# A change to a kernel

A Trainium2 kernel in Tile for eight cores. Each change is traced through the code before it is run; then its result is given, and at the end why.

## The inputs

From the reference program:

~~~python
D_MODEL = 1024
BATCH = 1
SEQ = 256
DEPTH = 1
A_HEAD_DIM = 64
A_HEADS = D_MODEL // A_HEAD_DIM
A_GROUP_SIZE = 4
A_KV_HEADS = A_HEADS // A_GROUP_SIZE
A_WIDTH = A_HEADS * A_HEAD_DIM
A_KV_WIDTH = A_KV_HEADS * A_HEAD_DIM
CMP_BLOCK = 32
CMP_STRIDE = 16
SEL_BLOCK = 64
N_SELECT = 16
WINDOW = 512
Q_BLOCK = 128
FORCE_SCORE = 1.0e4
POOL_WINDOWS = (2, 4, 8, 16)
B_WIDTH = D_MODEL
POOL_GROUP = B_WIDTH // len(POOL_WINDOWS)
HG_EXPAND = 128
C_WIDTH = D_MODEL
HG_HEADS = C_WIDTH // HG_EXPAND
HG_VDIM = C_WIDTH // HG_HEADS
HG_CHUNK = 64
N_BRANCH = 3
BRANCH_WIDTH = D_MODEL
NORM_EPS = 1e-6
SPLIT_SIZES = (
    A_WIDTH,
    A_KV_WIDTH, A_KV_WIDTH,
    A_KV_WIDTH, A_KV_WIDTH,
    A_KV_WIDTH, A_KV_WIDTH,
    3 * A_HEADS,
    A_WIDTH,
    B_WIDTH, B_WIDTH,
    C_WIDTH, C_WIDTH, C_WIDTH, C_WIDTH,
    N_BRANCH * D_MODEL,
)
SPLIT_POINTS = tuple(int(v) for v in np.cumsum(SPLIT_SIZES)[:-1])
N_IN = int(sum(SPLIT_SIZES))
_drawn_inputs = setup_float32
def setup_float32(seed: int = 0) -> dict:
    key = jax.random.key(0)
    ks = jax.random.split(key, 14)
    def nrm(k, shape, s):
        return jax.random.normal(k, shape, jnp.float32) * s
    return {
        'x': nrm(ks[0], (BATCH, SEQ, D_MODEL), 1.0),
        'pre_norm': 1.0 + nrm(ks[1], (DEPTH, D_MODEL), 0.05),
        'w_in': nrm(ks[2], (DEPTH, D_MODEL, N_IN), D_MODEL ** -0.5),
        'cmp_pe_k': nrm(ks[3], (DEPTH, CMP_BLOCK, A_HEAD_DIM), 0.1),
        'cmp_pe_v': nrm(ks[4], (DEPTH, CMP_BLOCK, A_HEAD_DIM), 0.1),
        'cmp_w_k': nrm(ks[5], (DEPTH, CMP_BLOCK, A_HEAD_DIM, A_HEAD_DIM), (CMP_BLOCK * A_HEAD_DIM) ** -0.5),
        'cmp_w_v': nrm(ks[6], (DEPTH, CMP_BLOCK, A_HEAD_DIM, A_HEAD_DIM), (CMP_BLOCK * A_HEAD_DIM) ** -0.5),
        'pool_w': nrm(ks[7], (DEPTH, len(POOL_WINDOWS), POOL_GROUP, POOL_GROUP), POOL_GROUP ** -0.5),
        'pool_scale': 1.0 + nrm(ks[8], (DEPTH, B_WIDTH), 0.1),
        'hgrn_lb_logits': nrm(ks[9], (DEPTH, C_WIDTH), 1.0),
        'hgrn_norm': 1.0 + nrm(ks[10], (DEPTH, C_WIDTH), 0.05),
        'w_branch': nrm(ks[11], (DEPTH, N_BRANCH, BRANCH_WIDTH, D_MODEL), BRANCH_WIDTH ** -0.5),
        'w_out': nrm(ks[12], (DEPTH, D_MODEL, D_MODEL), D_MODEL ** -0.5),
        'post_norm': 1.0 + nrm(ks[13], (DEPTH, D_MODEL), 0.05),
    }
def setup_float32(seed=0):
    import zlib
    import numpy as np
    out = dict(_drawn_inputs(seed))
    spreads = {}
    factors = {}
    for name, (base, spread) in spreads.items():
        noise = np.random.default_rng([zlib.crc32(name.encode()), seed]).standard_normal(out[name].shape)
        drawn = base * np.exp(spread * noise) if base else spread * noise
        out[name] = __import__('jax').numpy.asarray(drawn.astype(out[name].dtype))
    for name, factor in factors.items():
        out[name] = (out[name] * factor).astype(out[name].dtype)
    return out
def setup_inputs():
    return {k: jnp.asarray(v).astype(jnp.bfloat16) for k, v in setup_float32(0).items()}
~~~

## The kernel

This version passes the check below. Lines that stand in the diff are not repeated here, as marked.

~~~python
from contextlib import ExitStack
import numpy as np
import ml_dtypes
from concourse import mybir
import concourse.bass as bass
BF = mybir.dt.bfloat16
F32 = mybir.dt.float32
ET = mybir.EngineType
AF = mybir.ActivationFunctionType
OP = mybir.AluOpType
AX = mybir.AxisListType
NEG = -1.0e30
GROUP = [list(range(8))]
bf = ml_dtypes.bfloat16
COL_Q, COL_KV, COL_GATE, COL_SA = 0, 1024, 2560, 2608
COL_BV, COL_BS, COL_CQ, COL_CF, COL_CI, COL_CS, COL_MG = 3632, 4656, 5680, 6704, 7728, 8752, 9776
LEVELS = [64, 32, 16, 8, 4, 2, 1]
def input_shard_spec():
    return {}
def _attn_consts():
    q = np.arange(128)
    mq = np.where(q[None, :] > q[:, None], NEG, 0.0)
    c = np.arange(32)
    mc = np.zeros((128, 2, 32))
    for t in range(2):
        tok = t * 128 + q
        ok = (c[None, :] < 15) & (16 * c[None, :] + 31 <= tok[:, None])
# ... lines 28 to 40 stand in the diff
    secs = [(s > t)]
    for h in LEVELS:
        b = 2 * h
        same = (s // b) == (t // b)
        right = (t % b) >= h
        m = same & np.where(right, ((s % b) >= h) & (s <= t), ((s % b) < h) & (s > t))
        secs.append(m)
    secs.append(s <= t)
    e = np.concatenate(secs, axis=1)
    am = []
    for h in LEVELS:
        b = 2 * h
        tr = np.array([x for x in range(128) if x % b >= h])[None, :]
        am.append(((s // b) == (tr // b)) & ((s % b) < h))
    return np.concatenate([e] + am, axis=1).astype(np.float32).astype(bf)
def kernel(tc, ins, outs):
    nc = tc.nc
    V, S, G, T, Y = nc.vector, nc.scalar, nc.gpsimd, nc.tensor, nc.sync
    st = ExitStack()
    with st:
# ... lines 61 to 74 stand in the diff
        wv = ins["w_in"][0].rearrange("(k p) n -> p k n", p=128)
        ident = sb([128, 128], BF, "ident")
        sm0 = sb([128, 128], BF, "sm0")
        sm1 = sb([128, 128], BF, "sm1")
        G.memset(sm0[:], 0.0)
        G.memset(sm1[:], 0.0)
        pgain = sb([128, 128], BF, "pgain")
        ac = sb([128, 192], BF, "ac")
# ... lines 83 to 93 stand in the diff
        wb = sb([128, 3, 8, 128], BF, "wb")
        wo = sb([128, 8, 128], BF, "wo")
        pad = sb([128, 64], BF, "pad")
        def w_in(out, col, n):
            return lambda: Y.dma_start(out=out, in_=wv[:, :, col:col + n])
        def plain(out, in_):
            return lambda: Y.dma_start(out=out, in_=in_)
        st.enter_context(tc.manual_schedule(engines={ET.SP}))
        for arm in tc.SwitchCoreId([ET.SP], n=128):
            rank = arm.logical % 8
            g = rank // 2
            loads = [
                plain(x[:, 0], xv[:, 0]),
                plain(sm0[32:40, :], ins["pre_norm"][0].rearrange("(k p) -> k p", p=128)),
# ... lines 108 to 147 stand in the diff
            loads.append(plain(wo[:], ins["w_out"][0].rearrange("(j p) d -> p j d", p=128)[:, :, cs]))
            loads.append(plain(pgain[:], ins["post_norm"][0:1, cs].broadcast_to([128, 128])))
            for f in loads:
                f()
        mhalf = sb([128, 256], F32, "mhalf")
        wz = sb([128, 512], BF, "wz")
        def rsqrt(out, in_, scale, eps, eng=G):
            eng.tensor_scalar(out, in_, scale, eps, OP.mult, OP.add)
            G.tensor_tensor(out, out, mhalf[:, 0:out.shape[-1]], OP.pow)
        ss = sb([128, 2], F32, "ss")
        junk = sb([128, 2, 1024], BF, "junk")
        rs = sb([128, 2], F32, "rs")
        dg = sb([128, 2, 128], BF, "dg")
        hT = sb([128, 8, 256], BF, "hT")
        gain = sb([128, 8], F32, "gain")
        cols = sb([128, 128], BF, "cols")
        ALL = {ET.Activation, ET.PE, ET.DVE, ET.Pool}
        st.enter_context(tc.manual_schedule(engines=ALL))
        V.memset(wz[:], 0.0)
        G.memset(mhalf[:], -0.5)
        eps = sb([128, 1], F32, "eps")
        G.memset(eps[:], 1e-6)
        tick, tock = sb([128, 32], F32, "tick"), sb([128, 32], F32, "tock")
        def level(n):
            for i in range(n):
                V.memset(tick[:, i:i + 1], 0.0)
                G.tensor_copy(tock[:, i:i + 1], tick[:, i:i + 1])
        def role_x(table):
            S.preload_act_table_set(table)
            p = ps()
            for i in range(8):
                T.matmul(p[:], wz[:, 0:128], wz[:], start=True, stop=True)
            for a in range(2):
                S.activation(junk[:, a], x[:, a], AF.Square, accum_out=ss[:, a:a + 1])
                rsqrt(rs[:, a:a + 1], ss[:, a:a + 1], 1.0 / 1024, 1e-6)
            p = ps(BF)
            T.transpose(p[:, 0:128], sm0[:], ident[:])
            V.tensor_copy(gain[:], p[:, 32:40])
            for a in range(2):
                V.tensor_scalar(dg[:, a], ident[:], rs[:, a:a + 1], None, OP.mult)
                for i in range(2):
                    p = ps()
                    for k in range(4):
                        kk = 4 * i + k
                        T.matmul(p[:, k * 128:(k + 1) * 128], x[:, a, kk * 128:(kk + 1) * 128], dg[:, a], start=True, stop=True)
                    pv = p[:].rearrange("p (k t) -> p k t", k=4)
                    ho = hT[:, 4 * i:4 * i + 4, a * 128:(a + 1) * 128]
                    if i == 0:
                        V.tensor_tensor(ho, pv, gain[:, 0:4].unsqueeze(2).broadcast_to([128, 4, 128]), OP.mult)
                    else:
                        V.tensor_scalar(ho[:, 0], pv[:, 0], gain[:, 4:5], None, OP.mult)
# ... lines 199 to 205 stand in the diff
                T.matmul(out, w(k), hT[:, k, :], start=(k == 0), stop=(k == 7))
        def projM(out, w, a):
            for k in range(8):
                T.matmul(out, hT[:, k, a * 128:(a + 1) * 128], w(k), start=(k == 0), stop=(k == 7))
        def small_cols():
            p = ps(BF)
            T.transpose(p[:, 0:128], sm1[:], ident[:])
            V.tensor_copy(cols[:], p[:, 0:128])
# ... lines 214 to 236 stand in the diff
            G.memset(ckp[:], 0.0)
            xk = sb([128, 16, 16], BF, "xk")
# ... lines 239 to 244 stand in the diff
            G.memset(cvb[:], 0.0)
            for h in range(4):
                G.memset(cvb[h * 32:(h + 1) * 32, h, 64:65], 1.0)
            p = ps()
            projT(p[:, 0:256], lambda k: wkk[:, k, :])
            for i in range(2):
                V.tensor_copy(kz[0:64, i, 0, :], p[i * 64:(i + 1) * 64, 0:256])
                S.copy(kz[64:128, i, 1, :], p[i * 64:(i + 1) * 64, 0:256])
            qT = sb([128, 2, 256], BF, "qT")
            for c in range(2):
                p = ps()
                projT(p[:, 0:256], lambda k: wq[:, k, c * 128:(c + 1) * 128])
                (V.tensor_copy, S.copy)[c](qT[:, c, :], p[:, 0:256])
# ... lines 258 to 331 stand in the diff
            for a in range(2):
                pv = p[:, a * 128:(a + 1) * 128]
                for c in range(2):
                    T.matmul(pv, qT[:, c, a * 128:(a + 1) * 128], ckp[:, c].rearrange("p h c -> p (h c)"), start=(c == 0), stop=False)
                T.matmul(pv.rearrange("p (h c) -> p h c", h=4), ident[:], m_c[:, a].unsqueeze(1).broadcast_to([128, 4, 32]), start=False, stop=True)
            mc = sb([128, 8], F32, "mc")
            pv = p[:, 0:256].rearrange("p (g c) -> p g c", c=32)
            V.tensor_reduce(mc[:], pv, AX.X, OP.max)
            V.tensor_scalar(mc[:], mc[:], -1.0e29, None, OP.max)
            sc = sb([128, 8, 32], F32, "sc")
# ... lines 342 to 355 stand in the diff
                projM(pgt[:, a * 12:(a + 1) * 12], lambda k: wvg[:, k, 128:140], a)
            S.activation(tg[:].rearrange("p a n -> p (a n)"), pgt[:, 0:24], AF.Tanh, scale=0.5)
# ... lines 358 to 363 stand in the diff
            def mix_p(a):
                for c in range(2):
                    p = ps()
                    pv = p[:, 0:390].rearrange("p (y h d) -> p y h d", y=3, h=2)
                    pvs[a, c] = pv
                    T.matmul(pv[:, 0], pTc[:, a * 128:(a + 1) * 128], cvb[:, 2 * c:2 * c + 2, :], start=True, stop=True)
                    for i in range(2):
                        for hp in range(2):
                            for kt in range(a + 1):
                                T.matmul(pv[:, 1 + i, hp], pT[a][:, kt, i, 2 * c + hp, :], vaug[:, kt, i, :], start=(kt == 0), stop=(kt == a))
            def mix_w(a):
                dens = [sb([128, 3, 2], F32, f"den{a}{c}") for c in range(2)]
                for c in range(2):
                    V.tensor_scalar(dens[c][:], pvs[a, c][:, :, :, 64], 1.0e-30, None, OP.max)
                for c in range(2):
                    V.reciprocal(dens[c][:], dens[c][:])
                for c in range(2):
                    V.tensor_tensor(dens[c][:], dens[c][:], tgv[:, a, :, 2 * c:2 * c + 2], OP.mult)
                for c in range(2):
                    ow = sb([128, 3, 128], BF, f"ow{a}{c}")
                    V.tensor_tensor(
                        ow[:].rearrange("p y (h d) -> p y h d", h=2), pvs[a, c][:, :, :, 0:64],
                        dens[c][:].unsqueeze(3).broadcast_to([128, 3, 2, 64]), OP.mult)
                    ows[a, c] = ow
            def mix_t(a):
                po = ps()
                for c in range(2):
                    for y in range(3):
                        T.matmul(po[:, c * 128:(c + 1) * 128], ows[a, c][:, y, :], ident[:], start=(y == 0), stop=(y == 2))
                V.tensor_tensor(o_ac[a][:], po[:, 0:256].rearrange("p (c t) -> p c t", c=2), ga[:, :, a * 128:(a + 1) * 128], OP.mult)
            mix_p(0)
# ... lines 395 to 409 stand in the diff
            kk = sb([128, 2, 256], BF, "kk")
            kT = sb([128, 2, 256], BF, "ckT")
            t1 = sb([128, 2, 256], F32, "t1")
            sp = sb([128, 2, 256], F32, "sp")
            e = sb([128, 2, 2, 8, 128], BF, "e")
            zs = []
            for a in range(2):
                z = ps()
                projM(z[:, 0:256], lambda k: wcf[:, k, :], a)
                S.activation(t1[:, a], z[:, 0:256], AF.Abs)
                S.activation(t1[:, a], t1[:, a], AF.Exp, scale=-1.0)
                S.activation(t1[:, a], t1[:, a], AF.Ln, bias=1.0)
                V.scalar_tensor_tensor(lf[:, a], z[:, 0:256], 0.0, t1[:, a], OP.min, OP.subtract)
                V.scalar_tensor_tensor(sp[:, a], z[:, 0:256], 0.0, t1[:, a], OP.max, OP.add)
            qT = sb([128, 2, 256], BF, "cqT")
            vv = sb([128, 2, 256], BF, "cv")
            def proj_q(c):
                p = ps()
                projT(p[:, 0:256], lambda k: wcq[:, k, c * 128:(c + 1) * 128])
                V.tensor_copy(qT[:, c, :], p[:, 0:256])
            def proj_v(a, copy=V.tensor_copy):
                p = ps()
                projM(p[:, 0:256], lambda k: wci[:, k, :], a)
                copy(vv[:, a, :], p[:, 0:256])
            def decay(a):
                for h in range(2):
                    for i in range(2):
                        p = ps()
                        T.matmul(p[:], lf[:, a, h * 128:(h + 1) * 128], lv[:, a * 128 + i * 512:a * 128 + (i + 1) * 512], start=True, stop=True)
                        S.activation(e[:, h, a, 4 * i:4 * i + 4, :].rearrange("p l t -> p (l t)"), p[:], AF.Exp)
            def keys(a, copy=V.tensor_copy):
                p = ps(BF)
                for h in range(2):
                    T.transpose(p[:, h * 128:(h + 1) * 128], kk[:, a, h * 128:(h + 1) * 128], ident[:])
                copy(kT[:, :, a * 128:(a + 1) * 128], p[:, 0:256].rearrange("p (h t) -> p h t", h=2))
            hn = sb([128, 2], F32, "hn")
            kt = sb([128, 2, 2, 8, 128], BF, "kt")
            qt = sb([128, 2, 2, 8, 128], BF, "qt")
            am = sb([128, 2, 2, 448], BF, "am")
# ... lines 449 to 460 stand in the diff
                    sec = l + 1 - b
                    rhs = qt[:, h, b, sec, :].rearrange("p (n two m) -> p n two m", two=2, m=n)[:, :, 1, :]
                    T.matmul(p[:, l * 64:(l + 1) * 64].rearrange("p (n m) -> p n m", m=n), kt[:, h, b, sec, :], rhs, start=True, stop=True)
# ... lines 464 to 473 stand in the diff
                pos[b, h] = po
                o = po[:, 0:128]
                vb = vv[:, b, h * 128:(h + 1) * 128]
                T.matmul(o, vb, ad[:, h, b, :], start=True, stop=False)
                if b == 1:
                    T.matmul(o, vv[:, 0, h * 128:(h + 1) * 128], ad[:, h, 2, :], start=False, stop=False)
                for l, n in enumerate(LEVELS):
                    ov = o.rearrange("p (n two m) -> p n two m", two=2, m=n)[:, :, 1, :]
                    T.matmul(ov, vb, am[:, h, b, l * 64:(l + 1) * 64].rearrange("p (n m) -> p n m", m=n), start=False, stop=(l == 6))
                sq = sb([128, 128], BF, f"sq{h}{b}")
                S.activation(sq[:], o, AF.Square)
                V.scalar_tensor_tensor(on[:, b, h, :], o, hn[:, h:h + 1], gcc[:, h, b * 128:(b + 1) * 128], OP.mult, OP.mult)
                return sq
            rt = sb([128, 2, 2], F32, "rt")
            dr = sb([128, 2, 2, 128], BF, "dr")
            def norm_s(b, sqs):
                pn = ps()
                for h in range(2):
                    T.matmul(pn[:, h:h + 1], sqs[h][:], ones[:, 0:1], start=True, stop=True)
                rsqrt(rt[:, b], pn[:, 0:2], 1.0, 128e-6, V)
                for h in range(2):
                    V.tensor_scalar(dr[:, b, h], ident[:], rt[:, b, h:h + 1], None, OP.mult)
            def norm_t(b):
                pn = ps()
                T.matmul(pn[:, 0:256], ones[:], dr[:, b].rearrange("p h t -> p (h t)"), start=True, stop=True)
                V.tensor_tensor(o_ac[b][:], on[:, b], pn[:, 0:256].rearrange("p (h t) -> p h t", h=2), OP.mult)
            proj_q(0)
            decay(0)
            proj_q(1)
            for a in range(2):
                S.activation(kk[:, a], sp[:, a], AF.Exp, scale=-1.0)
            proj_v(0)
            keys(0)
            decayed(0, 0)
            decayed(0, 1)
            decay(1)
            proj_v(1, S.copy)
            keys(1, S.copy)
            S.preload_act_table_set("exp_and_others")
            V.tensor_scalar(hn[:], cols[:, 96:98], 0.5 * 128 ** 0.5, None, OP.mult)
            attend(0, 0)
# ... lines 515 to 551 stand in the diff
        for arm in tc.SwitchCoreId([ET.PE, ET.DVE, ET.Activation, ET.Pool], n=128, alike=(2, 4, 8, 16, 32, 64)):
            if arm.logical % 2 == 0:
# ... lines 554 to 564 stand in the diff
        acc = sb([128, 3, 256], F32, "acc")
        mg = [sb([128, 128], BF, f"mg{a}") for a in range(2)]
        ob = [sb([128, 130], BF, f"ob{a}") for a in range(2)]
        pss = sb([128, 2], F32, "pss")
        fs = sb([128, 2], F32, "fs")
        ov = outs[0][0].rearrange("(a p) d -> p a d", p=128)
        def y(n, rhs, a0, a1):
            p = ps()
            for j in range(8):
                T.matmul(p[:, a0:a1], wb[:, n, j, :], rhs(j), start=(j == 0), stop=(j == 7))
            V.scalar_tensor_tensor(acc[:, n, a0:a1], sg[:, n, a0:a1], 1.0, p[:, a0:a1], OP.add, OP.mult)
        with tc.collective(replica_groups=GROUP, shared_outs=[ev_b[:], *(t[:] for t in (*ev, *em, *eo))], sems=7) as cc:
            def gather(i, dst, src):
                n = cc.remote_dma_broadcast_einops(dst, src, remote_sem=cc.sems[i], repeat="R p f -> S p R f")
# ... lines 579 to 584 stand in the diff
                V.tensor_tensor(mg[a][:], acc[:, 0, t], acc[:, 2, t], OP.add)
                gather(3 + a, em[a][:], mg[a][:])
            def out(a):
                po = ps()
                for j in range(8):
                    T.matmul(po[:, 0:128], em[a][:, j, :], wo[:, j, :], start=(j == 0), stop=(j == 7))
                S.activation(junk[:, a, 0:128], po[:, 0:128], AF.Square, accum_out=pss[:, a:a + 1])
                V.tensor_tensor(ob[a][:, 0:128], po[:, 0:128], pg2[:], OP.mult)
                V.tensor_copy(ob[a][:, 128:129], pss[:, a:a + 1])
                V.tensor_tensor(ob[a][:, 129:130], pss[:, a:a + 1], ob[a][:, 128:129], OP.subtract)
                gather(5 + a, eo[a][:], ob[a][:])
            def final(a):
                V.tensor_reduce(fs[:, a:a + 1], eo[a][:, :, 128:130], AX.XY, OP.add)
                S.activation(fs[:, a:a + 1], fs[:, a:a + 1], AF.Ln, scale=0.25 / 1024, bias=eps[:])
                S.activation(fs[:, a:a + 1], fs[:, a:a + 1], AF.Exp, scale=-0.5)
                fin = sb([128, 1024], BF, f"fin{a}")
                V.tensor_scalar(fin[:].rearrange("p (r e) -> p r e", r=8), eo[a][:, :, 0:128], fs[:, a:a + 1], None, OP.mult)
                for h in range(2):
                    c = slice(h * 512, (h + 1) * 512)
                    V.tensor_tensor(fin[:, c], fin[:, c], x[:, a, c], OP.add)
                    Y.dma_start(out=ov[:, a, c], in_=fin[:, c])
            gather(0, ev_b[:], o_b[:].rearrange("p a b -> p (a b)"))
            gather(1, ev[0][:], o_ac[0][:].rearrange("p a b -> p (a b)"))
# ... lines 608 to 614 stand in the diff
            out(1)
            final(0)
            final(1)
~~~

## The check

Each version is built for the chip and then run in the instruction-level simulator with its race detector on. The run must end, and the outputs must be finite and agree with the reference within bounds. A version can fail by a data race, a semaphore race, a deadlock, NaN or inf, wrong values, a read of memory that it has not written, or a refusal by the build. The simulator fills memory that was never written with NaN and refuses most reads of bytes that still belong to an earlier tile. Tile gives a tile its slot at its first write; tiles of one tag take their slots in the order in which the code first writes them, while other ready work may be reordered; a deadlock over slots is found when the kernel is built. The race detector takes semaphore waits and drains, with what follows from them, as order. Queue order serves between TensorE's matmuls and transposes, except in the row-tile case below; on another engine it does not order a compute instruction's write after an earlier compute instruction's read, whatever the distance. It also counts as data races, when nothing orders them, two engines on one PSUM bank and 32-partition quadrant, reads included; two matmuls from different row tiles of one tiling mode into one bank and quadrant; and two Pool instructions in which different Q7 cores both read or both write the same 16 partitions, the cores being counted from each operand's start partition. A wait on an engine's compute instruction covers its earlier compute instructions. Most reads of SBUF or PSUM bytes last written under another tensor's name are refused, padding included.

## Change 1, to the kernel above

~~~diff
--- before.py
+++ after.py
@@ -28,13 +28,15 @@
         mc[:, t, :] = np.where(ok, 0.0, NEG)
     return np.concatenate([mq, mc.reshape(128, 64)], axis=1).astype(bf)
 def _pool_consts():
-    out = np.zeros((4, 128, 2, 256))
     s = np.arange(256)[:, None]
     t = np.arange(256)[None, :]
+    own, prev = np.zeros((4, 2, 128, 128)), np.zeros((4, 2, 16, 128))
     for g, w in enumerate((2, 4, 8, 16)):
         m = ((s <= t) & (s > t - w)) / np.minimum(t + 1, w) - (s == t)
-        out[g] = m.reshape(2, 128, 256).transpose(1, 0, 2)
-    return out.reshape(512, 512).astype(bf)
+        for a in range(2):
+            own[g, a] = m[a * 128:(a + 1) * 128, a * 128:(a + 1) * 128]
+        prev[g, 1] = m[112:128, 128:256]
+    return own.reshape(1024, 128).astype(bf), prev.reshape(128, 128).astype(bf)
 def _level_masks():
     s = np.arange(128)[:, None]
     t = np.arange(128)[None, :]
@@ -61,14 +63,17 @@
         st.enter_context(nc.allow_low_precision("bf16 operands"))
         st.enter_context(nc.allow_non_contiguous_dma("small strided loads"))
         P1 = st.enter_context(tc.sbuf_pool(name="sb", bufs=1))
-        PS = st.enter_context(tc.psum_pool(name="ps", bufs=8))
-        def ps(dt=F32):
-            return PS.tile([128, 512 if dt == F32 else 1024], dt, name="ps", tag="ps")
+        PS = [st.enter_context(tc.psum_pool(name=f"ps{i}", bufs=4)) for i in range(2)]
+        turn_of = [0]
+        def ps(dt=F32, k=None):
+            if k is None:
+                k = turn_of[0] = 1 - turn_of[0]
+            return PS[k].tile([128, 512 if dt == F32 else 1024], dt, name="ps", tag="ps")
         def sb(shape, dt, name):
             return P1.tile(shape, dt, name=name)
         c_id = nc.inline_tensor(np.eye(128).astype(bf), name="c_id")
         c_at = nc.inline_tensor(_attn_consts(), name="c_at")
-        c_pl = nc.inline_tensor(_pool_consts(), name="c_pl")
+        c_pl, c_pp = (nc.inline_tensor(c, name=n) for c, n in zip(_pool_consts(), ("c_pl", "c_pp")))
         c_lv = nc.inline_tensor(_level_masks(), name="c_lv")
         x = sb([128, 2, 1024], BF, "x")
         xv = ins["x"][0].rearrange("(a p) d -> p a d", p=128)
@@ -83,11 +88,12 @@
         wkk, wcc = sb([128, 8, 128], BF, "wkk"), sb([128, 8, 128], BF, "wcc")
         wvg = sb([128, 8, 140], BF, "wvg")
         wq, wsa = sb([128, 8, 256], BF, "wq"), sb([128, 8, 256], BF, "wsa")
-        wcf, wcq, wci, wcs, wbv, wbs = (sb([128, 8, 256], BF, n) for n in ("wcf", "wcq", "wci", "wcs", "wbv", "wbs"))
+        wcf, wcq, wci, wcs = (sb([128, 8, 256], BF, n) for n in ("wcf", "wcq", "wci", "wcs"))
+        wbv, wbs, pw = ([sb([128, k, 256], BF, f"{n}{a}") for a in range(2)] for n, k in (("wbv", 8), ("wbs", 8), ("pw", 2)))
+        pg, pp = ([sb([128, 128], BF, f"{n}{a}") for a in range(2)] for n in ("pg", "pp"))
         cw = {n: sb([128, 17, 64], BF, "cw" + n) for n in "kv"}
         for n in "kv":
             G.memset(cw[n][:, 16, :], 0.0)
-        pg, pw = sb([128, 2, 256], BF, "pg"), sb([128, 2, 256], BF, "pw")
         lv = sb([128, 1152], BF, "lv")
         lw = sb([128, 448], BF, "lw")
         wmg = sb([128, 3, 8, 128], BF, "wmg")
@@ -108,40 +114,50 @@
                 plain(x[:, 1], xv[:, 1]),
                 plain(ident[:], c_id[:, :]),
             ]
-            if rank % 2 == 0:
-                loads += [
+            a = rank % 2
+            small_b = [
+                w_in(wbv[a][:], COL_BV + g * 256, 256),
+                plain(pw[a][:], ins["pool_w"][0, g].rearrange("(k p) d -> p k d", p=128)),
+                plain(pg[a][:], c_pl[g * 256 + a * 128:g * 256 + (a + 1) * 128, :]),
+                plain(pp[a][0:16, :], c_pp[g * 32 + a * 16:g * 32 + (a + 1) * 16, :]),
+            ]
+            gate_b = w_in(wbs[a][:], COL_BS + g * 256, 256)
+            scale_b = plain(sm1[32:34, :], ins["pool_scale"][0].rearrange("(a p) -> a p", p=128)[2 * g:2 * g + 2, :])
+            if a == 0:
+                mine = [
                     plain(sm1[0:16, :], ins["cmp_pe_k"][0].rearrange("(j q) d -> j (q d)", q=2)),
                     plain(sm1[64:80, :], ins["cmp_pe_v"][0].rearrange("(j q) d -> j (q d)", q=2)),
+                    scale_b,
                     w_in(wkk[:, :, 0:64], COL_KV + 2 * 256 + g * 64, 64),
                     w_in(wkk[:, :, 64:128], COL_KV + 4 * 256 + g * 64, 64),
                     w_in(wq[:], COL_Q + g * 256, 256),
+                    plain(ac[:], c_at[:, :]),
                     w_in(wcc[:, :, 0:64], COL_KV + g * 64, 64),
                     w_in(wcc[:, :, 64:128], COL_KV + 256 + g * 64, 64),
-                    plain(ac[:], c_at[:, :]),
                     w_in(wvg[:, :, 0:64], COL_KV + 3 * 256 + g * 64, 64),
                     w_in(wvg[:, :, 64:128], COL_KV + 5 * 256 + g * 64, 64),
                     w_in(wvg[:, :, 128:140], COL_GATE + g * 12, 12),
                     plain(cw["k"][:, 0:16], ins["cmp_w_k"][0].rearrange("(j q) d e -> (q d) j e", q=2)),
                     plain(cw["v"][:, 0:16], ins["cmp_w_v"][0].rearrange("(j q) d e -> (q d) j e", q=2)),
+                    *small_b,
                     w_in(wsa[:], COL_SA + g * 256, 256),
+                    gate_b,
                 ]
             else:
-                loads += [
+                mine = [
                     plain(sm1[96:98, :], ins["hgrn_norm"][0].rearrange("(a p) -> a p", p=128)[2 * g:2 * g + 2, :]),
-                    plain(sm1[64:66, :], ins["pool_scale"][0].rearrange("(a p) -> a p", p=128)[2 * g:2 * g + 2, :]),
+                    scale_b,
                     w_in(wcf[:], COL_CF + g * 256, 256),
                     plain(lv[:], c_lv[:, 0:1152]),
                     w_in(wcq[:], COL_CQ + g * 256, 256),
                     plain(lw[:], c_lv[:, 1152:1600]),
                     w_in(wci[:], COL_CI + g * 256, 256),
-                    w_in(wbv[:], COL_BV + g * 256, 256),
-                    plain(pg[:].rearrange("p a b -> p (a b)"), c_pl[g * 128:(g + 1) * 128, :]),
-                    plain(pw[:], ins["pool_w"][0, g].rearrange("(k p) d -> p k d", p=128)),
-                    w_in(wbs[:], COL_BS + g * 256, 256),
+                    *small_b,
                     w_in(wcs[:], COL_CS + g * 256, 256),
-                    plain(pad[0:16, :], c_id[0:16, 0:64]),
-                    plain(pad[16:32, :], c_id[0:16, 0:64]),
+                    gate_b,
                 ]
+            mine += [plain(pad[2 * i:2 * i + 2, :], c_id[0:2, 0:64]) for i in range(20 - len(mine))]
+            loads += mine
             cs = slice(rank * 128, (rank + 1) * 128)
             loads += [w_in(wmg[:, n], COL_MG + n * 1024 + rank * 128, 128) for n in range(3)]
             loads += [plain(wb[:, n], ins["w_branch"][0][n].rearrange("(j p) d -> p j d", p=128)[:, :, cs]) for n in (1, 0, 2)]
@@ -199,7 +215,7 @@
                         for k in range(1, 4):
                             S.activation(ho[:, k], pv[:, k], AF.Copy, scale=gain[:, 4 + k:5 + k])
         o_ac = [sb([128, 2, 128], BF, f"o_ac{a}") for a in range(2)]
-        o_b = sb([128, 2, 256], BF, "o_b")
+        o_b = sb([128, 2, 128], BF, "o_b")
         sg = sb([128, 3, 256], F32, "sg")
         def projT(out, w):
             for k in range(8):
@@ -214,23 +230,64 @@
         def silu_z(w, z):
             for c in range(2):
                 projT(z[:, c * 256:(c + 1) * 256], lambda k: w[:, k, c * 128:(c + 1) * 128])
-        def silu_gate(w, name, z=None):
+        def silu_gate(w, name, z=None, n=256):
             if z is None:
                 z = ps()
                 silu_z(w, z)
-            t = sb([128, 512], F32, name + "_t")
-            S.activation(t[:], z[:], AF.Tanh, scale=0.5)
-            g = sb([128, 2, 256], F32, name)
-            V.scalar_tensor_tensor(g[:].rearrange("p a b -> p (a b)"), t[:], 1.0, z[:], OP.add, OP.mult)
+            t = sb([128, 2 * n], F32, name + "_t")
+            S.activation(t[:], z[:, 0:2 * n], AF.Tanh, scale=0.5)
+            g = sb([128, 2, n], F32, name)
+            V.scalar_tensor_tensor(g[:].rearrange("p a b -> p (a b)"), t[:], 1.0, z[:, 0:2 * n], OP.add, OP.mult)
             return g
         def merge_gate(n):
             z = ps()
             projT(z[:, 0:256], lambda k: wmg[:, n, k, :])
             S.activation(sg[:, n, :], z[:, 0:256], AF.Tanh, scale=0.5)
+        class PoolB:
+            def __init__(self, a):
+                self.a, self.t0 = a, 112 * a
+                self.n = 128 + 16 * a
+                self.vT = sb([128, 2, self.n], BF, f"b_vT{a}")
+                self.m = sb([128, 256], BF, f"b_m{a}")
+                self.mp = sb([128, 256], BF, f"b_mp{a}")
+                self.psc = sb([128, 2], F32, f"b_psc{a}")
+            def v(self, copy):
+                p = ps()
+                for c in range(2):
+                    for k in range(8):
+                        T.matmul(p[:, c * self.n:(c + 1) * self.n], wbv[self.a][:, k, c * 128:(c + 1) * 128],
+                                 hT[:, k, self.t0:256 - 128 * (1 - self.a)], start=(k == 0), stop=(k == 7))
+                copy(self.vT[:].rearrange("p c t -> p (c t)"), p[:, 0:2 * self.n])
+                V.tensor_scalar(self.psc[:], cols[:, 32:34], 0.5, None, OP.mult)
+            def mix(self, copy):
+                p = ps()
+                for c in range(2):
+                    T.matmul(p[:, 0:256], self.vT[:, c, self.n - 128:self.n], pw[self.a][:, c, :], start=(c == 0), stop=(c == 1))
+                copy(self.m[:], p[:, 0:256])
+                if self.a:
+                    p = ps()
+                    for c in range(2):
+                        T.matmul(p[0:16, 0:256], self.vT[:, c, 0:16], pw[self.a][:, c, :], start=(c == 0), stop=(c == 1))
+                    copy(self.mp[0:16, :], p[0:16, 0:256])
+            def z(self):
+                z = ps()
+                for c in range(2):
+                    for k in range(8):
+                        T.matmul(z[:, c * 128:(c + 1) * 128], wbs[self.a][:, k, c * 128:(c + 1) * 128],
+                                 hT[:, k, self.a * 128:(self.a + 1) * 128], start=(k == 0), stop=(k == 7))
+                self.g = silu_gate(None, f"gb{self.a}", z, 128)
+            def pool(self):
+                p = ps()
+                for c in range(2):
+                    o = p[:, c * 128:(c + 1) * 128]
+                    T.matmul(o, self.m[:, c * 128:(c + 1) * 128], pg[self.a][:], start=True, stop=not self.a)
+                    if self.a:
+                        T.matmul(o, self.mp[0:16, c * 128:(c + 1) * 128], pp[self.a][0:16, :], start=False, stop=True)
+                for c in range(2):
+                    V.scalar_tensor_tensor(o_b[:, c, :], p[:, c * 128:(c + 1) * 128], self.psc[:, c:c + 1], self.g[:, c, :], OP.mult, OP.mult)
         def role_a():
             m_q = ac[:, 0:128]
             m_c = ac[:, 128:192].rearrange("p (t c) -> p t c", t=2)
-            G.memset(o_b[:], 0.0)
             kz = sb([128, 2, 2, 256], BF, "kz")
             G.memset(kz[:], 0.0)
             ckp = sb([128, 2, 4, 32], BF, "ckp")
@@ -239,6 +296,8 @@
             G.memset(xk[:], 0.0)
             xvv = sb([128, 19, 32], BF, "xvv")
             G.memset(xvv[:], 0.0)
+            peb = sb([128, 19, 32], BF, "peb")
+            G.memset(peb[:], 0.0)
             vaug = sb([128, 2, 2, 65], BF, "vaug")
             G.memset(vaug[:], 1.0)
             cvb = sb([128, 4, 65], BF, "cvb")
@@ -258,74 +317,77 @@
             small_cols()
             mall = [sb([128, 2, 4], F32, f"mall{a}") for a in range(2)]
             rmp = {}
-            def row_max_s(a):
-                for i in range(2):
-                    for c in range(2):
-                        if a == 1 or c == 0:
-                            p = ps()
+            def row_max_s(a, i):
+                if a == 0:
+                    p = ps(k=1)
+                    pv = p[:].rearrange("p (h k) -> p h k", h=4)
+                for c in range(2):
+                    if a == 0:
                         rmp[a, i, c] = p
-                        if a == 0:
-                            pv = p[:].rearrange("p (h k) -> p h k", h=4)
-                            T.matmul(pv[:, 2 * c:2 * c + 2], qT[:, c, 0:128], kz[:, i, :, 0:128], start=True, stop=False)
-                            T.matmul(pv[:, 2 * c:2 * c + 2], ident[:], m_q.unsqueeze(1).broadcast_to([128, 2, 128]), start=False, stop=True)
-                        else:
-                            pv = p[:].rearrange("p (h k) -> p h k", h=2)
-                            T.matmul(pv, qT[:, c, 128:256], kz[:, i], start=True, stop=False)
-                            T.matmul(pv[:, :, 128:256], ident[:], m_q.unsqueeze(1).broadcast_to([128, 2, 128]), start=False, stop=True)
+                        T.matmul(pv[:, 2 * c:2 * c + 2], qT[:, c, 0:128], kz[:, i, :, 0:128], start=True, stop=False)
+                        T.matmul(pv[:, 2 * c:2 * c + 2], ident[:], m_q.unsqueeze(1).broadcast_to([128, 2, 128]), start=False, stop=True)
+                    else:
+                        rmp[a, i, c] = p = ps(k=1)
+                        pv = p[:].rearrange("p (h k) -> p h k", h=2)
+                        T.matmul(pv, qT[:, c, 128:256], kz[:, i], start=True, stop=False)
+                        T.matmul(pv[:, :, 128:256], ident[:], m_q.unsqueeze(1).broadcast_to([128, 2, 128]), start=False, stop=True)
             nb = [sb([128, 2, 4], F32, f"nb{a}") for a in range(2)]
             pq = [sb([128, 2, 4, 128 * (a + 1)], BF, f"pq{a}") for a in range(2)]
             pT = [sb([128, a + 1, 2, 4, 128], BF, f"pT{a}") for a in range(2)]
-            def row_max_r(a):
-                for i in range(2):
-                    for c in range(2):
-                        if a == 1:
-                            V.tensor_reduce(mall[1][:, i, 2 * c:2 * c + 2], rmp[a, i, c][:].rearrange("p (h k) -> p h k", h=2), AX.X, OP.max)
-                        elif c == 0:
-                            V.tensor_reduce(mall[0][:, i, :], rmp[a, i, c][:].rearrange("p (h k) -> p h k", h=4), AX.X, OP.max)
-                    V.tensor_scalar(nb[a][:, i, :], mall[a][:, i, :], -0.125, None, OP.mult)
-            def probs(a):
-                for i in range(2):
-                    for h in range(4):
-                        pv = rmp[a, i, h // 2][:].rearrange("p (h k) -> p h k", h=(2, 4)[a == 0])
-                        S.activation(pq[a][:, i, h, :], pv[:, h % 2 if a else h, :], AF.Exp, scale=0.125, bias=nb[a][:, i, h:h + 1])
+            def row_max_r(a, i):
+                for c in range(2):
+                    if a == 1:
+                        V.tensor_reduce(mall[1][:, i, 2 * c:2 * c + 2], rmp[a, i, c][:].rearrange("p (h k) -> p h k", h=2), AX.X, OP.max)
+                    elif c == 0:
+                        V.tensor_reduce(mall[0][:, i, :], rmp[a, i, c][:].rearrange("p (h k) -> p h k", h=4), AX.X, OP.max)
+                V.tensor_scalar(nb[a][:, i, :], mall[a][:, i, :], -0.125, None, OP.mult)
+            def probs(a, i):
+                for h in range(4):
+                    pv = rmp[a, i, h // 2][:].rearrange("p (h k) -> p h k", h=(2, 4)[a == 0])
+                    S.activation(pq[a][:, i, h, :], pv[:, h % 2 if a else h, :], AF.Exp, scale=0.125, bias=nb[a][:, i, h:h + 1])
             def turn(a, i, engs):
                 p = ps(BF)
                 for kt in range(a + 1):
                     for h in range(4):
                         T.transpose(p[:, (kt * 4 + h) * 128:(kt * 4 + h + 1) * 128], pq[a][:, i, h, kt * 128:(kt + 1) * 128], ident[:])
                     engs[kt](pT[a][:, kt, i], p[:, kt * 512:(kt + 1) * 512].rearrange("p (h q) -> p h q", h=4))
-            row_max_s(0)
-            row_max_r(0)
-            probs(0)
+            B = PoolB(0)
+            for a in range(2):
+                for i in range(2):
+                    row_max_s(a, i)
+            row_max_r(0, 0)
+            row_max_r(0, 1)
+            probs(0, 0)
+            probs(0, 1)
             colk, colv = cols[:, 0:16], cols[:, 64:80]
-            p = ps()
+            G.tensor_copy(peb[:, 0:16, :], colv.unsqueeze(2).broadcast_to([128, 16, 32]))
+            p = ps(k=0)
             projT(p[:, 0:256], lambda k: wcc[:, k, :])
-            for i, (dst, col) in enumerate(((xk, colk), (xvv, colv))):
+            zv = sb([128, 256], BF, "zv")
+            S.copy(zv[64:128, :], p[64:128, 0:256])
+            def blocks(eng, src, i, dst):
                 for q in range(2):
-                    lo = p[i * 64:(i + 1) * 64, 0:240].rearrange("p (c j q) -> p q j c", c=15, q=2)[:, q]
-                    hi = p[i * 64:(i + 1) * 64, 16:256].rearrange("p (c j q) -> p q j c", c=15, q=2)[:, q]
-                    d = dst[q * 64:(q + 1) * 64, 0:16, 0:15]
-                    cb = col[q * 64:(q + 1) * 64]
-                    V.tensor_tensor(d[:, 0:8, :], lo, cb[:, 0:8].unsqueeze(2).broadcast_to([64, 8, 15]), OP.add)
-                    V.tensor_tensor(d[:, 8:16, :], hi, cb[:, 8:16].unsqueeze(2).broadcast_to([64, 8, 15]), OP.add)
-            row_max_s(1)
-            row_max_r(1)
-            for a in range(2):
-                p = ps()
-                projM(p[:, 0:128], lambda k: wvg[:, k, 0:128], a)
-                S.copy(vaug[:, a, :, 0:64], p[:, 0:128].rearrange("p (n d) -> p n d", n=2))
-            p = ps()
+                    v = src[i * 64:(i + 1) * 64, q:q + 1]
+                    v = bass.AP(tensor=v.tensor, offset=v.offset, ap=[v.ap[0], [2, 16], [16, 15]])
+                    eng.tensor_copy(dst[q * 64:(q + 1) * 64, 0:16, 0:15], v)
+            row_max_r(1, 0)
+            blocks(V, p, 0, xk)
+            blocks(G, zv, 1, xvv)
+            row_max_r(1, 1)
+            probs(1, 0)
+            pv1 = ps(k=0)
+            for a in range(2):
+                projM(pv1[:, a * 128:(a + 1) * 128], lambda k: wvg[:, k, 0:128], a)
+            pk = ps(k=0)
             for j in range(16):
-                T.matmul(p[:, 0:16], cw["k"][:, j:j + 2, :].rearrange("p a b -> p (a b)"), xk[:, j, :], start=(j == 0), stop=(j == 15))
+                T.matmul(pk[:, 0:16], cw["k"][:, j:j + 2, :].rearrange("p a b -> p (a b)"), colk[:, j:j + 1].broadcast_to([128, 16]), start=(j == 0), stop=False)
+            for j in range(16):
+                T.matmul(pk[:, 0:16], cw["k"][:, j:j + 2, :].rearrange("p a b -> p (a b)"), xk[:, j, :], start=False, stop=(j == 15))
             for h in range(4):
                 b = (h % 2) * 64
-                S.copy(ckp[b:b + 64, h // 2, h, 0:15], p[0:64, 0:15])
-            probs(1)
-            p = ps()
-            for j in range(16):
-                T.matmul(p[:, 0:64], xvv[:, j:j + 4, :].rearrange("p a b -> p (a b)"), cw["v"][:, j, :], start=(j == 0), stop=(j == 15))
-            for h in range(4):
-                S.copy(cvb[h * 32:(h + 1) * 32, h, 0:64], p[0:32, 0:64])
+                S.copy(ckp[b:b + 64, h // 2, h, 0:15], pk[0:64, 0:15])
+            probs(1, 1)
+            S.copy(vaug[:, :, :, 0:64], pv1[:, 0:256].rearrange("p (a n d) -> p a n d", a=2, n=2))
             turn(0, 0, [V.tensor_copy])
             turn(0, 1, [V.tensor_copy])
             p = ps()
@@ -342,14 +404,13 @@
             V.tensor_tensor(sc[:], pv, mc[:].unsqueeze(2).broadcast_to([128, 8, 32]), OP.subtract)
             pqc = sb([128, 256], BF, "pqc")
             S.activation(pqc[:], sc[:].rearrange("p g c -> p (g c)"), AF.Exp, scale=0.125)
-            zs = ps()
-            projT(zs[:, 0:256], lambda k: wsa[:, k, 0:128])
-            turn(1, 0, [V.tensor_copy, V.tensor_copy])
-            p = ps(BF)
-            for a in range(2):
-                T.transpose(p[:, a * 128:(a + 1) * 128], pqc[:, a * 128:(a + 1) * 128], ident[:])
-            pTc = sb([128, 256], BF, "pTc")
-            S.copy(pTc[:], p[:, 0:256])
+            pvv = ps(k=0)
+            for j in range(16):
+                T.matmul(pvv[:, 0:64], peb[:, j:j + 4, :].rearrange("p a b -> p (a b)"), cw["v"][:, j, :], start=(j == 0), stop=False)
+            for j in range(16):
+                T.matmul(pvv[:, 0:64], xvv[:, j:j + 4, :].rearrange("p a b -> p (a b)"), cw["v"][:, j, :], start=False, stop=(j == 15))
+            for h in range(4):
+                S.copy(cvb[h * 32:(h + 1) * 32, h, 0:64], pvv[0:32, 0:64])
             tg = sb([128, 2, 12], F32, "tg")
             pgt = ps()
             for a in range(2):
@@ -358,6 +419,14 @@
             tg1 = sb([128, 2, 12], F32, "tg1")
             G.tensor_scalar(tg1[:], tg[:], 1.0, 0.25, OP.add, OP.mult)
             tgv = tg1[:].rearrange("p a (h y) -> p a y h", y=3)
+            zs = ps()
+            projT(zs[:, 0:256], lambda k: wsa[:, k, 0:128])
+            turn(1, 0, [V.tensor_copy, V.tensor_copy])
+            p = ps(BF)
+            for a in range(2):
+                T.transpose(p[:, a * 128:(a + 1) * 128], pqc[:, a * 128:(a + 1) * 128], ident[:])
+            pTc = sb([128, 256], BF, "pTc")
+            S.copy(pTc[:], p[:, 0:256])
             projT(zs[:, 256:512], lambda k: wsa[:, k, 128:256])
             turn(1, 1, [S.copy, V.tensor_copy])
             ows, pvs, mts = {}, {}, {}
@@ -395,15 +464,19 @@
             ga = silu_gate(None, "ga", zs)
             mix_w(0)
             mix_p(1)
-            merge_gate(1)
+            B.v(S.copy)
             mix_t(0)
             mix_w(1)
-            merge_gate(0)
+            B.mix(S.copy)
+            B.z()
             mix_t(1)
-            merge_gate(2)
+            B.pool()
+            for n in range(3):
+                merge_gate(n)
         def role_c():
             ones = sb([128, 128], BF, "ones")
             G.memset(ones[:], 1.0)
+            B = PoolB(1)
             G.memset(pad[:], 0.0)
             small_cols()
             lf = sb([128, 2, 256], BF, "lf")
@@ -449,12 +522,12 @@
             ad = sb([128, 2, 3, 128], BF, "ad")
             rstd = sb([128, 2, 256], F32, "rstd")
             on = sb([128, 2, 2, 128], F32, "on")
-            def decayed(b, h, eng_q=V):
+            def decayed(b, h, eng=V):
                 kb = kT[:, h, b * 128:(b + 1) * 128].unsqueeze(1)
                 qb = qT[:, h, b * 128:(b + 1) * 128].unsqueeze(1)
                 nk, nq = (slice(0, 8), slice(1, 8)) if b == 0 else (slice(0, 7), slice(0, 8))
-                V.tensor_tensor(kt[:, h, b, nk], e[:, h, b, nk], kb.broadcast_to([128, nk.stop - nk.start, 128]), OP.mult)
-                eng_q.tensor_tensor(qt[:, h, b, nq], e[:, h, b, nq], qb.broadcast_to([128, nq.stop - nq.start, 128]), OP.mult)
+                eng.tensor_tensor(kt[:, h, b, nk], e[:, h, b, nk], kb.broadcast_to([128, nk.stop - nk.start, 128]), OP.mult)
+                eng.tensor_tensor(qt[:, h, b, nq], e[:, h, b, nq], qb.broadcast_to([128, nq.stop - nq.start, 128]), OP.mult)
             def attend(b, h):
                 p = ps()
                 for l, n in enumerate(LEVELS):
@@ -464,10 +537,10 @@
                 V.tensor_tensor(am[:, h, b, :], p[:, 0:448], lw[:], OP.mult)
                 pd = ps()
                 T.matmul(pd[:, 0:128], kT[:, h, b * 128:(b + 1) * 128], qT[:, h, b * 128:(b + 1) * 128], start=True, stop=True)
-                V.tensor_tensor(ad[:, h, b, :], pd[:, 0:128], ident[:], OP.mult)
                 if b == 1:
                     T.matmul(pd[:, 128:256], kt[:, h, 0, 0, :], qt[:, h, 1, 7, :], start=True, stop=True)
                     S.copy(ad[:, h, 2, :], pd[:, 128:256])
+                V.tensor_tensor(ad[:, h, b, :], pd[:, 0:128], ident[:], OP.mult)
             pos = {}
             def values(b, h):
                 po = ps()
@@ -515,37 +588,18 @@
             attend(0, 1)
             decayed(1, 0)
             decayed(1, 1, G)
-            bv = sb([128, 2, 256], BF, "bv")
-            for a in range(2):
-                p = ps()
-                projM(p[:, 0:256], lambda k: wbv[:, k, :], a)
-                S.copy(bv[:, a, :], p[:, 0:256])
-            pooled = sb([128, 2, 256], BF, "pooled")
-            p = ps()
-            for c in range(2):
-                T.matmul(p[:, c * 256:(c + 1) * 256], bv[:, 0, c * 128:(c + 1) * 128], pg[:, 0, :], start=True, stop=False)
-                T.matmul(p[:, c * 256 + 128:(c + 1) * 256], bv[:, 1, c * 128:(c + 1) * 128], pg[:, 1, 128:256], start=False, stop=True)
-            S.copy(pooled[:].rearrange("p a b -> p (a b)"), p[:])
+            B.v(S.copy)
             gcc = silu_gate(wcs, "gc")
             attend(1, 0)
+            attend(1, 1)
+            B.mix(S.copy)
             s0 = [values(0, h) for h in range(2)]
-            zb = ps()
-            projT(zb[:, 0:256], lambda k: wbs[:, k, 0:128])
-            attend(1, 1)
             norm_s(0, s0)
-            projT(zb[:, 256:512], lambda k: wbs[:, k, 128:256])
-            gb = silu_gate(None, "gb", zb)
-            psc = sb([128, 2], F32, "psc")
-            V.tensor_scalar(psc[:], cols[:, 64:66], 0.5, None, OP.mult)
-            p = ps()
-            for c in range(2):
-                for k in range(2):
-                    T.matmul(p[:, c * 256:(c + 1) * 256], pw[:, k, c * 128:(c + 1) * 128], pooled[:, k, :], start=(k == 0), stop=(k == 1))
-            for c in range(2):
-                V.scalar_tensor_tensor(o_b[:, c, :], p[:, c * 256:(c + 1) * 256], psc[:, c:c + 1], gb[:, c, :], OP.mult, OP.mult)
-            norm_t(0)
+            B.z()
             s1 = [values(1, h) for h in range(2)]
             norm_s(1, s1)
+            norm_t(0)
+            B.pool()
             norm_t(1)
             for n in (1, 0, 2):
                 merge_gate(n)
@@ -554,11 +608,11 @@
                 role_x("exp_and_others")
                 role_a()
             else:
-                level(11)
+                level(2)
                 role_x("natural_log_exp_and_others")
                 role_c()
         pg2 = sb([128, 128], BF, "pg2")
-        ev_b = sb([128, 8, 512], BF, "ev_b")
+        ev_b = sb([128, 8, 256], BF, "ev_b")
         ev = [sb([128, 8, 256], BF, f"ev{a}") for a in range(2)]
         em = [sb([128, 8, 128], BF, f"em{a}") for a in range(2)]
         eo = [sb([128, 8, 130], BF, f"eo{a}") for a in range(2)]
@@ -579,6 +633,7 @@
                 cc.wait_inc(cc.sems[i], n, acquire=[dst])
             def merged(a):
                 t = slice(a * 128, (a + 1) * 128)
+                y(1, lambda j: ev_b[:, 2 * (j // 2) + a, (j % 2) * 128:(j % 2 + 1) * 128], a * 128, (a + 1) * 128)
                 for n in (0, 2):
                     y(n, lambda j: ev[a][:, 2 * (j // 2) + n // 2, (j % 2) * 128:(j % 2 + 1) * 128], a * 128, (a + 1) * 128)
                 V.tensor_tensor(acc[:, 0, t], acc[:, 0, t], acc[:, 1, t], OP.add)
@@ -608,7 +663,6 @@
             gather(2, ev[1][:], o_ac[1][:].rearrange("p a b -> p (a b)"))
             S.preload_act_table_set("natural_log_exp_and_others")
             G.tensor_scalar(pg2[:], pgain[:], 0.5, None, OP.mult)
-            y(1, lambda j: ev_b[:, 2 * (j // 2) + 1, (j % 2) * 256:(j % 2 + 1) * 256], 0, 256)
             merged(0)
             merged(1)
             out(0)
~~~

### Trace

**1. The diff in order.**
- `_pool_consts` returns `own` (1024×128) and `prev` (128×128).
- PSUM becomes two pools of 4 banks with an alternating `turn_of`, or a forced `k`.
- `wbv`, `wbs`, `pw`, `pg`, `pp` become per-parity lists.
- The load lists are padded to 20.
- `o_b` halves to [128,2,128] and `ev_b` to [128,8,256].
- `silu_gate` gains `n`, and `PoolB` is new.
- `role_a` gains `peb` and `zv`, per-`i` row maxima, a hand-built access pattern and Pool copies.
- `role_c`: Pool takes both halves of one `decayed`, two lines of `attend` swap, and the old branch-B code goes.
- `y(1, …)` moves into `merged(a)`.

**2. Pool constants.** Row `g*256 + a*128` of `own` is (g,a), and row `g*32 + a*16` of `prev` is (g,a) in blocks of 16. For t=128 and window 16, s starts at 113, inside 112..127. Both indices agree with the `small_b` slices.

**3. Branch B algebra.** Does applying `pool_w` before the window change values? Both are linear, on different axes. For a=1, `t0`=112 and n=144, so `vT[:, c, 16:144]` holds tokens 128..255 and `vT[:, c, 0:16]` holds 112..127. For a=0, n=128 and the hT slice is 0:128. `self.mp[0:16]` is written before its only read, also 0:16. In `v`, 2·144=288 fp32 columns fit one bank. Each c group closes before the next `start`, so cleared bits hurt no open sum. The K=16 matmul follows a K=128 one into the same columns; these are not two row tiles of one tiling mode.

**4. Loads.** For a=0: 14 entries, four of `small_b`, `wsa` and `gate_b` make 20, so no pads. For a=1: 7+4+2=13, and 7 pads write rows 0..13. `scale_b` lands in sm1 rows 32..33, which become `cols[:, 32:34]`, the source of `psc`. Each arm reads only the list entry of its own parity.

**5. PSUM slots in role_a.** `row_max_s` first-writes 2 tiles for a=0 and 4 for a=1, six in pool 1 with four slots. Can PE block for ever? Tile 5 needs tile 1, whose last reader is `probs(0,0)`; that needs `row_max_r(0,0)`, which needs only tile 1. Tile 6 needs `probs(0,1)` likewise. Neither ACT nor DVE has a later PE result in front of those. Then pool 0 takes the `wcc` tile, `pv1` and `pk`, three of four. `pk` waits on `xk` from DVE, queued behind `row_max_r(1,0)`, whose tiles are already produced. `probs(1,1)` follows the `ckp` copies, which follow `pk`; no cycle forms. In the later mixing `zs` and four `pvs` tiles, with the tile of `B.v`, can be alive together across two pools. How `alike` treats `turn_of` is not shown.

**6. The hand-built pattern.** `ap=[v.ap[0], [2, 16], [16, 15]]` reads q + 2j + 16c, at most 1+30+224=255. The tile row is 512 wide and `zv` is 256, so it stays in the row. The old `lo`/`hi` pair gives the same index: for j=8, 16+16c+q. Only `zv[64:128]` is written and only i=1 reads it. Pool reads `zv`, which is SBUF, so no PSUM operand reaches Pool.

**7. Compression sums.** The positional term is now added by matmul, through `peb` and `colk`. `peb` also fills c=15..31, so `cvb` rows past 14 become nonzero. Does that reach the output? Masked scores are about -1e30 against a floor of -1e29, so the exponential is 0 there and those rows weigh nothing. Rows 16..18 of `peb` are memset, so `peb[:, j:j+4]` at j=15 reads written bytes.

**8. Pool neighbours, first pair.** Pool's order in `role_a` is the full memsets, then `G.memset(cvb[h*32:(h+1)*32, h, 64:65], 1.0)`, then the new `G.tensor_copy(peb[:, 0:16, :], …)`. At h=1 the start is 32, so core 0 writes partitions 32..47. In the `peb` copy, started at 0, core 2 writes 32..47. Is there a wait between them? The copy needs `cols` from DVE and the `peb` memset, which precedes the cvb memsets. DVE's `cols` copy follows PE transposes and the `kz` copies; those need the `kz` memset, not cvb. Nothing printed orders the pair. In the old code the next Pool operation was `tg1`, behind ACT's `cvb` copies, which wait for the full `cvb` memset but not for the later memsets of column 64.

**9. Second pair.** `blocks(G, zv, 1, xvv)` at q=0 reads `src[64:128]`, so core 0 reads 64..79. The `peb` copy before it reads `cols[:, 64:80]` over all 128 partitions, so core 4 reads 64..79. At q=1 core 0 writes xvv 64..79, where core 4 wrote peb 64..79. The waits of `blocks` are for ACT's `zv` copy and the early `xvv` memset. ACT has consumed nothing of `peb`; its first reader is the `pvv` matmul, later on PE. The Trainium skill's GPSIMD Engine Reference says consecutive Pool instructions are no barrier between the Q7 cores: a core starts the next instruction when its own share is done. The tensors differ, so no tracked dependency supplies a wait. By the check's stated rule, different cores reading or writing the same 16 partitions, this is a race. The rule names partitions, not bytes. Were only shared bytes meant, the pair would be harmless.

**10. After it.** `tg1` on Pool follows ACT's tanh of `pgt`, issued on PE behind `pvv`, which waits for `xvv`. That pair is ordered.

**11. role_c and tail.** `decayed(1, 1, G)` uses SBUF operands from partition 0 throughout, so cores match. In `attend`, ACT and DVE read the `pd` bank; Tile serializes two engines on one bank of a tensor. `ev_b[:, 2*(j//2)+a, …]` picks rank 2g+a, which wrote token half a. Both roles now write all of `o_b`, so the removed memset leaves no gap. SBUF growth is a few KiB.

**12. Weighing.** Values, slots and initialisation trace clean. The unordered Pool pairs of steps 8 and 9 are present on every schedule, since the Pool order is fixed and no printed wait separates them. The doubt is whether the builder adds a wait, or the detector asks for shared bytes. The forecast is a data race between the `peb` copy and its Pool neighbours.

Verdict before the run: it fails with a data race (chance of passing: 42 in 100).

### Result

The version passed the check.

## Why change 1 passed

A near version was refused by the build:

~~~text
ValueError: I-4428 (InstTensorCopy): ins[0], tensor 'ps_4414', is in PSUM, which the Pool engine (nc.gpsimd) cannot read or write, and the compiler refuses it. Issue this instruction on nc.vector or nc.scalar, or give it a tensor in SBUF
~~~

From that version to this one:

~~~diff
--- before.py
+++ after.py
@@ -364,12 +364,14 @@
             p = ps(k=0)
             projT(p[:, 0:256], lambda k: wcc[:, k, :])
-            def blocks(eng, i, dst):
+            zv = sb([128, 256], BF, "zv")
+            S.copy(zv[64:128, :], p[64:128, 0:256])
+            def blocks(eng, src, i, dst):
                 for q in range(2):
-                    v = p[i * 64:(i + 1) * 64, q:q + 1]
+                    v = src[i * 64:(i + 1) * 64, q:q + 1]
                     v = bass.AP(tensor=v.tensor, offset=v.offset, ap=[v.ap[0], [2, 16], [16, 15]])
                     eng.tensor_copy(dst[q * 64:(q + 1) * 64, 0:16, 0:15], v)
             row_max_r(1, 0)
-            blocks(V, 0, xk)
-            blocks(G, 1, xvv)
+            blocks(V, p, 0, xk)
+            blocks(G, zv, 1, xvv)
             row_max_r(1, 1)
             probs(1, 0)
~~~

The easiest break was the value half of the key/value blocks handed to Pool. `projT(p[:, 0:256], ...)` leaves both halves in PSUM. The rule, from the PSUM skill page and repeated by the message, is that Pool can neither read nor write PSUM.

The near version issued `blocks(G, 1, xvv)`, with `v` sliced from `p`. The build refused an `InstTensorCopy` because `ins[0]` is in PSUM. The message gives the tile as `ps_4414`. Between the two versions only that call's Pool reads move from PSUM to SBUF, and this version builds, so the refused operand is its `p`.

This version puts `S.copy(zv[64:128, :], p[64:128, 0:256])` first. ScalarE may read PSUM, and Pool then reads only SBUF through `blocks(G, zv, 1, xvv)`. The key half stays on VectorE, in `blocks(V, p, 0, xk)`, which may read PSUM.

The staging keeps the values. Only `zv[64:128]` is written, and i=1 reads only those partitions. The offsets q + 2j + 16c stop at 1 + 30 + 224 = 255, inside the 256 columns.

The bfloat16 `zv` costs nothing further, since `xvv` is bfloat16 too. The position term is added by matmul from `peb`.

On a chip. No chip run of this version is shown, and a pass in the simulator leaves that open.

The trace in hindsight. Step 9 went wrong in concluding "this is a race", and step 12 in forecasting one from both pairs. Step 8 says only that nothing printed orders its pair, and that holds. Step 6 had already closed the near version's fault.

Step 9 said "The tensors differ, so no tracked dependency supplies a wait", and took from this that the builder leaves its Pool pair unordered. That was not checked. Tile places the waits between ordinary compute instructions like these itself, so the absence of a wait in the source proves little.

The core arithmetic stands. `G.tensor_copy(peb[:, 0:16, :], ...)` has core 4 reading partitions 64 to 79 of `cols`, while `blocks(G, zv, 1, xvv)` has core 0 reading `zv` there. Those operands share no bytes, nor do `cvb` and `peb` in step 8.

The passing version contains both pairs, and the run reported no race. The check's rule names partitions, not bytes, so the pass points to waits that Tile placed between them; the built waits are not shown. That the operands are disjoint settles nothing under that rule. That Tile places the waits should have lowered the certainty of "present on every schedule" in step 12.

To carry over. When a copy is moved to Pool, check that every operand is in SBUF, and that a staging copy writes all the partitions and columns Pool then reads. In Tile, a missing explicit wait between two Pool instructions on separate tensors does not by itself establish a race.
